# A change to a kernel

A Trainium2 kernel in raw Bass. Each change is traced through the code before it is run; then its result is given, and at the end why.

## The inputs

From the reference program:

~~~python
D_MODEL = 1024
BATCH = 1
SEQ = 256
DEPTH = 2
N_MIXERS = 2
N_RET_LAYERS = (DEPTH + 1) // 2
N_MLA_LAYERS = DEPTH // 2
DN_ALPHA = (2.0 * DEPTH) ** 0.25
DN_BETA = (8.0 * DEPTH) ** -0.25
LN_EPS = 1e-5
ROPE_BASE = 10000.0
RET_HEADS = 4
RET_DK = D_MODEL // RET_HEADS
RET_DV = 2 * RET_DK
RET_HK = RET_HEADS * RET_DK
RET_HV = RET_HEADS * RET_DV
RET_IN = 2 * RET_HK + 2 * RET_HV
RET_CHUNK = 128
MLA_HEADS = 8
MLA_NOPE = 128
MLA_ROPE = 64
MLA_VDIM = 128
MLA_Q_RANK = 384
MLA_KV_RANK = 256
MLA_IN = MLA_Q_RANK + MLA_KV_RANK + MLA_ROPE
MLA_QBLOCK = 128
PEER_HEADS = 8
PEER_NKEYS = 128
PEER_EXPERTS = PEER_NKEYS * PEER_NKEYS
PEER_DKEY = 256
PEER_HALF = PEER_DKEY // 2
PEER_TOPK = 16
PEER_TOKEN_BLOCK = 128
DEPTH_2 = 1
CHUNK = 64
QBLK = 128
MEM_LEN = 256
EPS = 1e-6
POOL_WIDTH = D_MODEL // 4
POOL_GROUPS = 4
POOL_GDIM = POOL_WIDTH // POOL_GROUPS
POOL_WINDOWS = (2, 4, 8, 16)
RWKV_WIDTH = D_MODEL // 4
RWKV_HEAD = 64
RWKV_HEADS = RWKV_WIDTH // RWKV_HEAD
def setup_inputs(seed=0):
    out = dict(first_inputs(seed))
    for name, value in second_inputs(seed + 1).items():
        if name != "x":
            out[name + "_2"] = value
    return out
def setup_inputs(seed=0):
    import zlib
    import numpy as np
    out = dict(_drawn_inputs(seed))
    spreads = {}
    factors = {'ret_gn_g': 8.0,
     'ret_gn_b': 7.889,
     'mla_q_norm': 8.0,
     'mla_kv_norm': 8.0,
     'mix_norm_g_2': 2.836,
     'pool_scale_2': 7.436,
     'rwkv_w2_2': 7.55,
     'rwkv_a0_2': 5.796,
     'rwkv_k_k_2': 6.921,
     'rwkv_k_a_2': 4.163,
     'rwkv_ln_w_2': 8.0,
     'rwkv_ln_b_2': 8.0,
     'diff_q_norm_2': 6.175,
     'diff_k_norm_2': 6.185,
     'diff_lk1_2': 4.37,
     'diff_lk2_2': 4.976,
     'diff_subln_2': 5.862,
     'xa_norm_g_2': 8.0,
     'mem_norm_g_2': 8.0,
     'xa_q_norm_2': 8.0,
     'xa_k_norm_2': 8.0,
     'ffn_norm_g_2': 12.47,
     'ffn_conv_b_2': 17.614}
    for name, (base, spread) in spreads.items():
        noise = np.random.default_rng([zlib.crc32(name.encode()), seed]).standard_normal(out[name].shape)
        drawn = base * np.exp(spread * noise) if base else spread * noise
        out[name] = __import__('jax').numpy.asarray(drawn.astype(out[name].dtype))
    for name, factor in factors.items():
        out[name] = (out[name] * factor).astype(out[name].dtype)
    return out
~~~

## The kernel

This version passes the check below. Parts that the changes do not touch are left out, as marked.

~~~python
from contextlib import ExitStack
import numpy as np
import concourse.bass as bass
from concourse import mybir
F32 = mybir.dt.float32
F32R = mybir.dt.float32r
I32 = mybir.dt.int32
U32 = mybir.dt.uint32
BF16 = mybir.dt.bfloat16
ALU = mybir.AluOpType
ACT = mybir.ActivationFunctionType
AX = mybir.AxisListType.X
P = 128
T = 256
TB = T // P
D = 1024
KD = D // P
# ... lines 18 to 21 left out
SB_AT = 16512
# ... lines 23 to 31 left out
PH, NK, TOPK = 8, 128, 16
HC = 2 * PH
HALF = NK // 2
# ... lines 35 to 48 left out
D_FF = 2816
FF_TILES = D_FF // P
TWO_PI_HI = 6.28125
TWO_PI_LO = float(2 * np.pi - 6.28125)
ROUND = 12582912.0
# ... lines 54 to 59 stand in the diff
FIRST_GROUP = 47
HIDDEN_BANKS = (6, 7, 2, 3)
STORE_LAG = 6
BY_ACT = ("ret_in0", "ret_in1", "ret_in2", "ret_in3", "ret_in4", "ret_in5", "ret_out",
          "slots0", "slots1", "slots2", "slots3", "diff_v", "pool_in", "mix_out",
# ... lines 65 to 85 left out
def weight_plan(phases):
    plan = []
    for phase in phases:
        if phase == "retention":
            for n in range(6):
                plan.append((f"ret_in{n}", rows("ret_w_in", 0, KD, n * 1024, 1024)))
            plan.append(("ret_out", rows("ret_w_out", 0, RET_HV // P, 0, D)))
        if phase.startswith("peer"):
            l = int(phase[-1])
            for n in range(2):
                plan.append((f"{phase}_q{n}", rows("peer_w_q", l, KD, n * 1024, 1024)))
            plan.append((phase + "_u", [("u_turned", l, n, P, ((0, 1024),)) for n in range(NK)]))
            plan.append((phase + "_v", [("peer_v", l, n, P, ((0, 1024),)) for n in range(NK)]))
        if phase == "mla":
            plan.append(("mla_in", rows("mla_w_in", 0, KD, 0, MLA_IN)))
# ... lines 101 to 105 left out
        if phase == "mixers":
            for n in range(4):
                plan.append((f"slots{n}", rows("w_in_2", 0, KD, POOL_W + n * 512, 512)))
            plan.append(("diff_v", rows("w_in_2", 0, KD, POOL_W + 2048, DIFF_W)))
            plan.append(("pool_in", rows("w_in_2", 0, KD, 0, POOL_W)))
            plan.append(("mix_out", [("w_out_2", 0, k * P, P, ((0, D),)) for k in MIX_OUT_ROWS]))
        if phase == "cross":
            for n, w in enumerate(("xa_wk_2", "xa_wq_2", "xa_wv_2", "xa_wo_2")):
                plan.append((w, rows(w, 0, KD, 0, D)))
        if phase == "ffn":
            for n in range(6):
                w = min(4, FF_TILES - 4 * n) * P
                plan.append((f"up{n}", [("ffn_w_up_2", 0, k * P, P, ((n * 512, w), (D_FF + n * 512, w)))
                                        for k in range(KD)]))
# ... lines 120 to 143 left out
    before = np.tile(np.concatenate([s < t, s <= t], 1).astype(np.float32), (2, 1))
# ... lines 145 to 165 left out
def turned(x):
    u = np.asarray(x["peer_u"]).reshape(-1, NK, NK, KD, P)
    keys = np.asarray(x["peer_sub_keys"]).reshape(-1, 2, PH, NK, P)
# ... lines 169 to 176 left out
class Last:
# ... lines 178 to 181 left out
    def mark(self, sem, by=1):
        n = self.counts.setdefault(id(sem), Count())
        self.last = (sem, n.up(by))
        return sem, by
    def set(self, sem, n):
        self.counts[id(sem)] = Count(n)
        self.last = (sem, n)
# ... lines 189 to 198 left out
class Steps:
    def __init__(self, sem, names):
        self.sem, self.names = sem, names
        self.at = {name: i + 1 for i, name in enumerate(names)}
    def of(self, name):
        return self.sem, self.at[name]
# ... lines 205 to 223 left out
def build(nc, x, out, phases=PHASES):
    ctx = ExitStack()
    with ctx:
        def sem(name):
            return ctx.enter_context(nc.semaphore(name))
        ARENA = 32768
        LASTING = TB * D + 2 * P + RING * SLOT + 3072 + 4 * T + 640
        sb = nc.alloc_sbuf_tensor_at("sb", [P, LASTING + ARENA], F32, offset=SB_AT)
# ... lines 232 to 239 left out
        lasting.take(4, T)
        stats = lasting.take(4, 2, 6)
        mv = lasting.take(2, 2)
        var8 = lasting.take(8, 2)
        rstd = lasting.take(16)
# ... lines 245 to 250 stand in the diff
        hT = split_parts.take(2, KD, T)
        hT_bits = nc.alloc_sbuf_tensor_at("hT_bits", [P, 2 * KD * T], F32, offset=SB_AT + 4 * (LASTING + ARENA))
        ring_hi = split_parts.take(SPLIT, SLOT)
        ring_lo = split_parts.take(SPLIT, SLOT)
        halves = nc.alloc_sbuf_tensor_at("halves", [P, 4096], BF16, offset=SB_AT + 4 * pair_at)
        half_parts = Memory(halves, 0, 4096)
        j_onehot = half_parts.take(2, 4, P)
        gate_onehot = half_parts.take(2, 3, 4, P)
        hid = Memory(sb, pair_at + 2560, 768).take(3, T)
# ... lines 260 to 266 stand in the diff
        tile_w = Memory(weights, 0, 3 * 2 * T).take(3, 2, T)
        hidden_kept = [nc.dram_tensor(f"hidden{l}", (NK, P, T), F32, kind="Internal").ap() for l in range(2)]
        second = nc.alloc_sbuf_tensor_at("second", [P, 2 * KD * T], F32R, offset=SB_AT + 4 * LASTING)
        hT2 = Memory(second, 0, 2 * KD * T).take(2, KD, T)
        memory_hi_lo = nc.alloc_sbuf_tensor_at("memory_hi_lo", [P, 2 * KD * T], F32R, offset=SB_AT + 4 * (LASTING + 2048))
        hTm = Memory(memory_hi_lo, 0, 2 * KD * T).take(2, KD, T)
        hid_parts = nc.alloc_sbuf_tensor_at("hid_parts", [P, 2 * FF_TILES * T], F32R, offset=SB_AT + 4 * (LASTING + 16384))
# ... lines 274 to 277 left out
        def ps(b0, n, parts=P):
            return psum[0:parts, b0:b0 + n, :].rearrange("p a b -> p (a b)")
        ring_loaded = [sem(f"ring_loaded{n}") for n in range(RING)]
        chunks_done = sem("chunks_done")
        psum_for_vec, psum_for_act = sem("psum_for_vec"), sem("psum_for_act")
        vec_served, act_served = sem("vec_served"), sem("act_served")
        vec_for_act, act_for_vec = sem("vec_for_act"), sem("act_for_vec")
        vec_for_pe, act_for_pe = sem("vec_for_pe"), sem("act_for_pe")
# ... lines 286 to 291 stand in the diff
        weights_hi, weights_ready = sem("weights_hi"), sem("weights_ready")
        chunk_hi, tile_hi, chunk_split, pool_split = sem("chunk_hi"), sem("tile_hi"), sem("chunk_split"), sem("pool_split")
        keys_loaded = sem("keys_loaded")
        alibi_loaded, norm_loaded = sem("alibi_loaded"), sem("norm_loaded")
        x_loaded, early_loaded = sem("x_loaded"), sem("early_loaded")
        input_loaded, params_loaded, phase_done = sem("input_loaded"), sem("params_loaded"), sem("phase_done")
        mem_loaded = sem("mem_loaded")
        q_taken = []
        stored, out_ready = sem("stored"), sem("out_ready")
        mix_pe, mix_vec, mix_act, mix_pool = sem("mix_pe"), sem("mix_vec"), sem("mix_act"), sem("mix_pool")
# ... lines 302 to 320 left out
        def norm_col(name, l):
            at = sum(2 if n.startswith("ln") else 1 for n in NORMS[:NORMS.index(name)]) + l
            return norm_cols[:, KD * at:KD * (at + 1)]
# ... lines 324 to 336 left out
        for phase in phases:
# ... lines 338 to 357 left out
            if phase.startswith("peer"):
                l = int(phase[-1])
                a["G"] = m.take(NK, T)
# ... lines 361 to 363 left out
                a["s"] = up.take(TB, HC, NK)
                a["s2"], a["cand"], a["cand2"] = up.take(HC, NK), up.take(PH, TOPK * TOPK), up.take(PH, TOPK * TOPK)
# ... lines 366 to 390 left out
            if phase == "mixers":
# ... lines 392 to 416 left out
                a["mem"], a["memT"] = over(bt, TB, D), over(turn, KD, T)
# ... lines 418 to 454 left out
                a["aoff"] = [over(hT_bits[:, w * KD * T + 4 * T:w * KD * T + 8 * T], *B2) for w in range(2)]
                a["Mt"] = over(hT_bits[:, 2 * T:4 * T], 2, 2, P)
                a["y"], a["ysq"] = over(hT_bits[:, KD * T + 2 * T:KD * T + 4 * T], PU, C), over(square[:, 0:512], PU, C)
# ... lines 458 to 473 left out
            if phase == "cross":
# ... lines 475 to 477 left out
                a["kT"], a["qT"] = m.take(KD, T), m.take(KD, T)
# ... lines 479 to 482 left out
            if phase == "ffn":
                a["hn"], a["hid"] = m.take(TB, D), m.take(4, T)
# ... lines 485 to 490 left out
        gates_before, experts_before, peers_before = {}, {}, {}
        for n, phase in enumerate(p for p in phases if p.startswith("peer")):
            gates_before[phase], experts_before[phase], peers_before[phase] = n * GROUPS, n * NK, n
# ... lines 494 to 496 left out
        def stored_by(d0, i):
            return 16 * sum(1 for e in range(d0 + i + 1) if e % NK % 3 == i % 3)
        def loaded_by(d0, i):
            return 16 * ((d0 + i) // 4 + 1)
# ... lines 501 to 503 left out
        def _(sync):
# ... lines 505 to 524 left out
            def keep_hidden(phase, i):
                d0 = experts_before[phase]
                sync.wait_ge(gelu_done, d0 + i + 1)
                sync.dma_start(hidden_kept[int(phase[4])][i], hid[:, i % 3, :]).then_inc(hid_stored[i % 3], 16)
            def fetch_hidden(phase, i):
                d0 = experts_before[phase]
                sync.wait_ge(hid_stored[i % 3], stored_by(d0, i))
                if i < 4:
                    sync.wait_ge(onehots_used, gates_before[phase] + GROUPS)
                else:
                    sync.wait_ge(multiplied, d0 + i - 3)
# ... lines 536 to 576 left out
        for phase in phases:
# ... lines 578 to 631 left out
        def _(pe):
# ... lines 633 to 643 left out
            def passes(o, a, b, first, last):
                for i, (p, q) in enumerate(((0, 0), (0, 1), (1, 0))):
                    mm = pe.matmul(o, a[p], b[q], start=(first and i == 0),
                                   stop=(last and i == 2), skip_group_check=True)
                return mm
            def panel(key, lhs, form, b0, tiles, fed=None, streamed=False, between=None):
                kk = end[key] - begin[key]
                for k in range(kk):
# ... lines 652 to 675 left out
                    mm.then_inc(chunks_done, 1)
# ... lines 677 to 690 left out
            def stream_T(src, first=False):
                hold(range(4))
                for tb in range(TB):
# ... lines 694 to 697 left out
                    for k in range(KD):
# ... lines 699 to 705 left out
            hk = split_of(hT)
            def four_by_four(k):
                return hk(k % KD)
            def pe_retention(a):
# ... lines 710 to 723 left out
                for hd in range(RET_HEADS):
                    for mb in range(TB):
                        for d in range(2):
                            mm = pe.matmul(ps(4 + hd, 1)[:, mb * T:(mb + 1) * T],
                                           a["kT"][:, 2 * hd + d, mb * P:(mb + 1) * P], a["qT"][:, 2 * hd + d, :],
                                           start=(mb == 0 and d == 0), stop=(d == 1), skip_group_check=True)
# ... lines 730 to 762 left out
                panel("ret_out", lambda k: split_of(hT2 if k < KD else hT)(k % KD), "tokens", 4, D, fed=0, between=second_half)
                banks.lend(range(4, 8), "v")
            def pe_peer(phase, a):
# ... lines 766 to 771 left out
                pe.wait_ge(keys_loaded, 32 * (peers_before[phase] + 1))
                for n in range(2):
                    wait_all((q, later)[n])
                    for tb in range(TB):
                        b0 = 4 * (1 - n) + 2 * tb
                        hold([b0, b0 + 1])
                        for i in range(8):
                            mm = pe.matmul(ps(b0 + i // 4, 1)[:, (i % 4) * P:(i % 4 + 1) * P],
                                           a["qT"][:, 8 * n + i, tb * P:(tb + 1) * P], a["keys"][:, n, i * P:(i + 1) * P],
                                           start=(i % 4 == 0), stop=True, skip_group_check=True)
# ... lines 782 to 784 left out
                d0, base = experts_before[phase], gates_before[phase]
                def hidden(i):
                    n, bank = u0 + i, HIDDEN_BANKS[i % 4]
                    arrived(n)
                    if i < 4:
                        hold([bank])
# ... lines 791 to 796 stand in the diff
                                           stop=(k == KD - 1 and w == 2))
                    mm.then_inc(chunks_done, 1)
                def turn_routes():
                    pe.wait_ge(vec_for_pe, to_pe.up())
                    hold([0, 1])
                    for w in range(3):
# ... lines 803 to 807 left out
                def gates(g):
# ... lines 809 to 814 left out
                    for q in range(4):
                        for p in range(3):
                            mm = pe.matmul(ps(4 + buf, 1)[:, q * P:(q + 1) * P], j_onehot[:, buf, q, :],
                                           gate_onehot[:, buf, p, q, :], start=(q == 0 and p == 0), stop=(p == 2),
                                           skip_group_check=True)
                    mm.then_inc(onehots_used, 1)
                for i in range(NK):
# ... lines 822 to 826 left out
                for i in range(NK):
                    n, buf = v0 + i, i % 3
                    arrived(n)
                    pe.wait_ge(weights_ready, d0 + i + 1)
                    v = parts(n)
                    for tb in range(TB):
                        if i == 0:
                            hold([2 * tb, 2 * tb + 1])
                        if i == 0 and tb == 1:
                            pe.wait_ge(gelu_done, d0 + NK)
                        for c in range(2):
                            for w, (p, q) in enumerate(((0, 0), (0, 1), (1, 0))):
                                mm = pe.matmul(ps(2 * tb + c, 1), tile_w[:, buf, p, tb * P:(tb + 1) * P],
                                               v[q][:, c * BANK:(c + 1) * BANK],
                                               start=(i == 0 and w == 0), stop=(i == NK - 1 and w == 2), skip_group_check=True)
                        if i == NK - 1 and tb == 0:
                            mm.then_inc(psum_for_vec, 1)
                    mm.then_inc(chunks_done, 1)
# ... lines 845 to 847 left out
            def pe_mla(a):
# ... lines 849 to 862 left out
                for n in range(2):
                    b0 = 4 * (1 - n)
                    hold(range(b0, b0 + 3))
                    for k in range(3):
# ... lines 867 to 877 left out
                        mm.then_inc(chunks_done, 1)
                    toks += [banks.lend([b0, b0 + 1], "a"), banks.lend([b0 + 2], "v")]
                for n in range(2):
                    b0 = 4 * (1 - n)
                    hold(range(b0, b0 + 4))
                    for k in range(2):
# ... lines 884 to 894 left out
                        mm.then_inc(chunks_done, 1)
# ... lines 896 to 905 left out
                for n in range(2):
                    hold(range(4 * n, 4 * n + 4))
                    for tb in range(TB):
                        for i in range(4):
                            hd = 4 * n + i
                            o = ps(4 * n + 2 * tb + i // 2, 1)[:, (i % 2) * T:(i % 2 + 1) * T]
                            pe.matmul(o, a["qnT"][:, hd, tb * P:(tb + 1) * P], a["knT"][:, hd, :],
                                      start=(i % 2 == 0), stop=False, skip_group_check=True)
                            mm = pe.matmul(o, a["qrT"][:, hd, tb * P:(tb + 1) * P], a["krT"],
                                           start=False, stop=True, skip_group_check=True)
# ... lines 916 to 920 left out
                for n in range(2):
                    wait_all(back[n])
                    hold([2 * n, 2 * n + 1])
                    for i in range(4):
                        for kb in range(TB):
                            mm = pe.matmul(ps(2 * n + i // 2, 1)[:, (i % 2) * T:(i % 2 + 1) * T],
                                           a["v"][:, kb, (4 * n + i) * VDIM:(4 * n + i + 1) * VDIM], a["pT"][n][:, i, kb, :],
                                           start=(i % 2 == 0 and kb == 0), stop=(kb == 1), skip_group_check=True)
# ... lines 929 to 933 left out
            def pe_mixers(a):
# ... lines 935 to 938 left out
                def units(b0, wide, lhs, rhs, us=range(PU), begin_=True, last=True, parts_=P):
                    per, begun = BANK // wide, set()
                    for u in us:
                        b = b0 + u // per
                        mm = pe.matmul(ps(b, 1, parts_)[:, (u % per) * wide:(u % per + 1) * wide], lhs(u), rhs(u),
                                       start=(begin_ and b not in begun), stop=last, skip_group_check=True)
# ... lines 945 to 962 left out
                for w, wt in enumerate(("w2", "a2")):
                    for hb in range(2):
                        mm = pe.matmul(ps(4 + w, 1)[:, hb * T:(hb + 1) * T], a[wt][:, hb * P:(hb + 1) * P], a["zm"][:, 6, :],
                                       start=(hb == 0), stop=True, skip_group_check=True)
                tell(mm, "lora")
                for c in range(NC_):
                    mm = pe.matmul(ps(6 + c // 2, 1, C)[:, (c % 2) * T:(c % 2 + 1) * T], a["zm"][:, 7, c * C:(c + 1) * C], a["g2"],
                                   start=(c % 2 == 0), stop=True, skip_group_check=True)
# ... lines 971 to 979 left out
                for w in range(2):
                    for tb in range(TB):
                        for hd in range(4):
                            at = ((w * TB + tb) * 4 + hd) * 2
                            mm = pe.matmul(ps(1, 1)[:, at:at + 2], a["sq"][:, w, hd, tb * P:(tb + 1) * P], a["each"],
                                           start=(at == 0), stop=True, skip_group_check=True)
# ... lines 986 to 1001 left out
                for hd in range(4):
                    for tb in range(TB):
                        mm = pe.matmul(ps(2 + hd // 2, 1)[:, (hd % 2) * T + tb * P:(hd % 2) * T + (tb + 1) * P],
                                       a["wide"][:, tb, hd, :, :].rearrange("p c v -> p (c v)"), ident, start=(hd % 2 == 0 and tb == 0), stop=True,
                                       skip_group_check=True)
# ... lines 1007 to 1015 left out
                for b in range(1, LEVELS):
# ... lines 1017 to 1055 left out
                    if b == 3:
                        pe.wait_ge(*vec_told.of("sm1"))
                        pe.wait_ge(*pool_told.of("pairs"))
                        for u in range(PU):
                            pe.matmul(ps(1, 1, C)[:, 2 * u:2 * u + 2], chunk("rk")(u), a["each"], start=(u == 0), stop=True,
                                      skip_group_check=True)
# ... lines 1062 to 1236 left out
        def _(vec):
# ... lines 1238 to 1248 left out
            def split_to(end_):
                while n_split.n < min(end_, n_chunks):
# ... lines 1251 to 1258 left out
                    else:
                        vec.wait_ge(ring_loaded[n % RING], 16 * (n // RING + 1))
                        if n >= SPLIT:
                            vec.wait_ge(chunks_done, n - SPLIT + 1)
# ... lines 1263 to 1268 left out
            def panel_done(key):
                split_to(end[key] + SPLIT)
                vec.wait_ge(chunks_done, end[key])
# ... lines 1272 to 1282 left out
            def add_block(key, b0, tb, scale, mark):
                if tb == 0:
                    from_psum()
                else:
                    vec.wait_ge(chunks_done, end[key])
# ... lines 1288 to 1327 left out
            def take_columns(ahead, g=None, b=None):
                for i in range(KD // 2):
                    from_psum()
                    for k in range(2 * i, 2 * i + 2):
# ... lines 1332 to 1334 left out
                        elif b is None:
# ... lines 1336 to 1340 left out
                    hi, lo = (hT[:, w, 2 * i:2 * i + 2, :] for w in range(2))
# ... lines 1342 to 1357 left out
            def feed(key, src, first=0):
                for k in range(first, end[key] - begin[key], 4):
                    if k >= KD:
                        split_to(begin[key] + k - 4 + SPLIT)
                        vec.wait_ge(chunks_done, begin[key] + k - 4)
                    w = min(4, end[key] - begin[key] - k)
                    hi, lo = (hT[:, i, k % KD:k % KD + w, :] for i in range(2))
# ... lines 1365 to 1388 left out
            def vec_retention(a, phase):
# ... lines 1390 to 1486 left out
                turned(hT, 0)
# ... lines 1488 to 1520 left out
            def add_stream(key, b0):
# ... lines 1522 to 1528 left out
                if key != "down":
                    vec.tensor_copy(misc[:, 511:512], iota[:, 0:1]).then_inc(*own.mark(phase_done))
# ... lines 1531 to 1543 left out
            def served():
                return own.mark(vec_served)
            def from_psum():
                vec.wait_ge(psum_for_vec, psum_v.up())
            def rooted(v, scale, eps):
                vec.tensor_scalar(v, v, scale, eps, ALU.mult, ALU.add).then_inc(*own.mark(vec_for_act))
# ... lines 1550 to 1556 stand in the diff
                c, r = a["c"], rstd[:, 0:4]
                vec.wait_ge(act_for_vec, from_act.up())
                vec.tensor_scalar(r[:, 0:2], r[:, 0:2], 1.0 / Q_RANK, LN_EPS, ALU.mult, ALU.add).then_inc(*own.next())
                vec.tensor_scalar(r[:, 2:4], r[:, 2:4], 1.0 / KV_RANK, LN_EPS, ALU.mult, ALU.add).then_inc(*own.mark(vec_for_act))
                raw = ps(4, 4).rearrange("p (b c) -> p b c", b=TB)
                vec.tensor_copy(c[:, :, Q_RANK + KV_RANK:], raw[:, :, Q_RANK + KV_RANK:MLA_IN]).then_inc(*own.next())
# ... lines 1563 to 1584 left out
                take_split(hT[:, 0, 0:5, :], hT[:, 1, 0:5, :], 0, 3, 5 * T)
# ... lines 1586 to 1622 left out
                for n in range(2):
                    from_psum()
                    take_split(hT[:, 0, 4 * n:4 * n + 4, :], hT[:, 1, 4 * n:4 * n + 4, :], 2 * n, 2)
                    vec.tensor_copy(a["tmp"][:, 0, 0:1], iota[:, 0:1]).then_inc(*own.mark(vec_for_pe))
                ln_stream("mla_out", 4, phase, "peer1")
            def vec_mixers(a):
# ... lines 1629 to 1779 left out
                for b in range(1, LEVELS):
# ... lines 1781 to 1804 left out
                    if b == 4:
                        combine(0)
                        done()
                        round_to(hT[:, 0, 0:2, :], a["poolT"]).then_inc(*own.next())
                        done()
                        vec.tensor_tensor(hT[:, 1, 0:2, :], a["poolT"], hT[:, 0, 0:2, :].bitcast(F32), ALU.subtract).then_inc(*tell("poolhT"))
# ... lines 1811 to 1858 left out
                round_to(hT[:, 0, 4:8, :], full4).then_inc(*own.next())
                done()
                vec.tensor_tensor(hT[:, 1, 4:8, :], full4, hT[:, 0, 4:8, :].bitcast(F32), ALU.subtract).then_inc(*tell("diff"))
# ... lines 1862 to 1879 left out
                round_to(hT[:, 0, 2:4, :], a["rT"]).then_inc(*own.next())
                done()
                vec.tensor_tensor(hT[:, 1, 2:4, :], a["rT"], hT[:, 0, 2:4, :].bitcast(F32), ALU.subtract).then_inc(*tell("rwkv"))
# ... lines 1883 to 1885 left out
            def vec_cross(a, phase):
# ... lines 1887 to 1916 left out
                vec.wait_ge(chunks_done, end["xa_wq_2"])
# ... lines 1918 to 1928 left out
                vec.tensor_copy(misc[:, 510:511], iota[:, 0:1]).then_inc(*own.mark(vec_for_act))
# ... lines 1930 to 1948 left out
                vec.wait_ge(chunks_done, end["xa_wv_2"])
                vec.tensor_copy(a["v"][:, 1, :], ps(2, 2)).then_inc(*served())
                more(1, "xa_wo_2")
                for half in range(2):
                    part = slice(4 * half, 4 * half + 4)
                    vec.wait_ge(act_for_vec, from_act.up())
                    vec.tensor_tensor(hT[:, 1, part, :], ps(4 + 2 * half, 2).rearrange("p (k t) -> p k t", t=T),
                                      hT[:, 0, part, :].bitcast(F32), ALU.subtract).then_inc(*served())
                    done()
                    vec.tensor_copy(misc[:, 509:510], iota[:, 0:1]).then_inc(*own.mark(vec_for_pe))
                add_stream("xa_wo_2", 0)
            def vec_ffn(a):
                vec.wait_ge(params_loaded, loads["ffn"])
                for n in range(6):
# ... lines 1963 to 1982 left out
                    hid_ = a["hid"][:, 0:w, :]
# ... lines 1984 to 2002 left out
            def vec_peer(a, phase):
                first_u, first_v = begin[phase + "_u"], begin[phase + "_v"]
                d0, base, G = experts_before[phase], gates_before[phase], a["G"]
# ... lines 2006 to 2086 left out
                def onehots(g):
                    buf = g % 2
                    if g >= 2:
                        vec.wait_ge(onehots_used, base + g - 1)
                    for q in range(4):
                        t = 4 * g + q
                        vec.tensor_scalar(j_onehot[:, buf, q, :], iota_half, routes[:, 1, t:t + 1], None, ALU.is_equal).then_inc(
                            *own.next())
                        for p in range(3):
# ... lines 2096 to 2101 stand in the diff
                def weigh(i):
                    vec.wait_ge(weights_hi, d0 + i + 1)
                    vec.tensor_tensor(tile_w[:, i % 3, 1, :], G[:, i, :], tile_w[:, i % 3, 0, :].bitcast(F32),
                                      ALU.subtract).then_inc(*own.mark(weights_ready))
# ... lines 2106 to 2111 stand in the diff
                        vec.wait_ge(act_for_vec, from_act.up())
                    if i == TURN_AFTER + 1:
                        take_routes()
                    for g in group_after.get(i + 2, []):
                        onehots(g)
                    k = i + 3 - NK
                    if 0 <= k < NK:
# ... lines 2119 to 2121 left out
                    if 0 <= k + 1 < NK:
                        apply_gates(k + 1)
                n_split.n = first_v + NK
                own.last = (chunk_split, split_count[first_v + NK - 1])
# ... lines 2126 to 2148 left out
        def _(act):
# ... lines 2150 to 2160 left out
            def hi_to(end_):
                while ahead.n < end_:
# ... lines 2163 to 2165 left out
                    if n >= SPLIT:
                        act.wait_ge(chunks_done, n - SPLIT + 1)
                    act.activation(ring_hi[0:k, n % SPLIT, 0:wide], ring[0:k, n % RING, 0:wide], ACT.Copy).then_inc(tile_hi, 1)
# ... lines 2169 to 2174 left out
            def copy_turned(dst, b0, nb=2):
                act.wait_ge(psum_for_act, psum_a.up())
                act.activation(dst.rearrange("p a b -> p (a b)"), ps(b0, nb), ACT.Copy).then_inc(*own.mark(act_served))
# ... lines 2178 to 2183 left out
            def act_retention(a):
# ... lines 2185 to 2198 left out
                for n, b0 in enumerate((4, 0, 0, 0)):
# ... lines 2200 to 2207 left out
                    act.wait_ge(chunks_done, end[key])
                    dst = (a["v"], a["g"])[n // 2][:, :, (n % 2) * 1024:(n % 2 + 1) * 1024]
                    for tb in range(TB):
                        i = act.activation(dst[:, tb, :], ps(b0 + 2 * tb, 2), ACT.Copy if n < 2 else ACT.Silu)
# ... lines 2212 to 2217 left out
            def tell_vec():
                done()
                act.activation(misc[:, 508:509], iota[:, 0:1], ACT.Copy).then_inc(*own.mark(act_for_vec))
# ... lines 2221 to 2224 left out
            def act_mla(a):
                act.wait_ge(chunks_done, end["mla_in"])
# ... lines 2227 to 2232 left out
                for key, dst in (("mla_uq", "qnT"), ("mla_ukv", "knT")):
                    for n in range(2):
                        act.wait_ge(chunks_done, end[f"{key}{n}"])
                        act.activation(a[dst][:, 4 * n:4 * n + 4, :].rearrange("p a b -> p (a b)"), ps(4 * (1 - n), 2),
                                       ACT.Copy).then_inc(*own.mark(act_served))
                act.wait_ge(psum_for_act, psum_a.up())
                act.activation(a["qrT"].rearrange("p a b -> p (a b)"), ps(4, 4, ROPE), ACT.Copy).then_inc(*own.mark(act_served))
# ... lines 2240 to 2249 left out
            def act_mixers(a):
# ... lines 2251 to 2260 left out
                def apart(dst, src, name):
                    for w, d in enumerate(dst):
                        act.activation(d, src(w), ACT.Copy).then_inc(*(tell(name) if w else own.next()))
# ... lines 2264 to 2267 left out
                def slots(n, b0, dst, name):
                    hi_to(end[f"slots{n}"] + 2)
                    act.wait_ge(chunks_done, end[f"slots{n}"])
                    act.activation(dst, ps(b0, 2).rearrange("p (s t) -> p s t", t=T), ACT.Copy).then_inc(*tell(name))
# ... lines 2272 to 2286 left out
                act.activation(a["qk"][:, 0], ps(0, 2).rearrange("p (s t) -> p s t", t=T), ACT.Copy).then_inc(*tell("q"))
# ... lines 2288 to 2308 left out
                act.wait_ge(chunks_done, end["diff_v"])
                act.activation(a["pv"][:, :, POOL_W:], ps(5, 3).rearrange("p (b c) -> p b c", c=BANK)[:, 0::2, :], ACT.Copy).then_inc(*tell("dv"))
# ... lines 2311 to 2317 left out
                act.activation(a["wide"], bcast(a["qki"][:, 1], 4, C), ACT.Copy).then_inc(*tell("wide"))
# ... lines 2319 to 2324 left out
                act.wait_ge(chunks_done, end["pool_in"])
                act.activation(a["pv"][:, :, 0:POOL_W], ps(1, 3).rearrange("p (b c) -> p b c", c=BANK)[:, 0::2, 0:POOL_W], ACT.Copy).then_inc(*tell("pl"))
                from_pe("bT")
                act.activation(a["RB"][:, :, P:], ps(4, 2).rearrange("p (u t) -> p u t", t=P), ACT.Copy).then_inc(*tell("bT"))
                hi_to(end["pool_in"] + 3)
                def levels(b):
                    for half, us in zip("AB", HALVES):
                        from_pe(f"X{b}{half}")
                        act.activation(a["X"][:, us[0]:us[-1] + 1, :], ps(6 + us[0] // 4, 1).rearrange("p (u t) -> p u t", t=P),
                                       ACT.Copy).then_inc(*tell(f"X{b}{half}"))
# ... lines 2335 to 2343 left out
                act.activation(flat(a["kT"]), ps(0, 2), ACT.Copy).then_inc(*tell("kT"))
# ... lines 2345 to 2348 left out
                act.activation(flat(a["d"]), ps(0, 2, C), ACT.Copy).then_inc(*tell("d"))
# ... lines 2350 to 2356 left out
                act.activation(a["AkV"], ps(0, 1).rearrange("p (u v) -> p u v", u=PU), ACT.Copy).then_inc(*tell("AkV"))
# ... lines 2358 to 2362 left out
                act.activation(a["G1"][:, 4:, :].rearrange("p (b two) t -> p b two t", two=2), av(6, 2)[:, :, :, 0:P], ACT.Copy).then_inc(*tell("G1B"))
                from_vec_("G1A")
                act.activation(a["U0"].rearrange("p (b two) v -> p b two v", two=2), av(4, 4)[:, :, :, P:], ACT.Copy).then_inc(*tell("U0"))
                exps(3)
                from_pe("pT")
                for i in range(2):
                    act.activation(a["pT"][:, 2 * i:2 * i + 2].rearrange("p h k t -> p (h k t)"), ps(2 * i, 2), ACT.Copy).then_inc(
# ... lines 2370 to 2378 left out
                def mem_half(half, b0):
                    from_pe(f"memT{half}")
                    gains_ = norm_col("mem_norm_g_2", 0)
                    for k in range(4 * half, 4 * half + 4):
                        act.activation(a["memT"][:, k, :], ps(b0 + k % 4 // 2, 1)[:, (k % 2) * T:(k % 2 + 1) * T], ACT.Copy,
# ... lines 2384 to 2386 left out
                    act.activation(hTm[:, 0, part, :], a["memT"][:, part, :], ACT.Copy).then_inc(*tell(f"mem{half}"))
                hi_to(begin["mix_out"] + 5)
                mem_half(0, 6)
                hi_to(begin["mix_out"] + 7)
                from_pe("gT")
                for w in range(2):
                    act.activation(a["rT"][w * C:(w + 1) * C].rearrange("p h (c t) -> p (h c) t", c=NC_), columns4(4)(w), ACT.Copy).then_inc(
                        *(tell("rT") if w else own.next()))
# ... lines 2395 to 2401 stand in the diff
                    return v.rearrange("p b h -> p (b h)")[:, i:i + 1]
                hi_to(wk + 3)
                root(rstd[:, 0:1])
                hi_to(wk + 4)
                root(rstd[:, 1:2])
                hi_to(end["xa_wk_2"] + 2)
                act.wait_ge(chunks_done, end["xa_wk_2"])
# ... lines 2409 to 2416 left out
                for i in range(KD):
                    act.activation(a["kT"][:, i, :], ps(4 + i // 2, 1)[:, (i % 2) * T:(i % 2 + 1) * T], ACT.Copy,
                                   scale=a["cols"][:, 0, i % 2:i % 2 + 1]).then_inc(*(own.mark(act_served) if i == 7 else own.next()))
                hi_to(end["xa_wq_2"] + 2)
                act.wait_ge(chunks_done, end["xa_wq_2"])
                act.activation(a["qT"][:, 4:8, :].rearrange("p a b -> p (a b)"), ps(2, 2), ACT.Copy).then_inc(*own.mark(act_served))
# ... lines 2423 to 2443 left out
                act.wait_ge(chunks_done, end["xa_wv_2"])
                act.activation(a["v"][:, 0, :], ps(0, 2), ACT.Copy).then_inc(*own.mark(act_served))
                hi_to(end["xa_wv_2"] + 3)
                for half in range(2):
                    act.wait_ge(psum_for_act, psum_a.up())
                    act.activation(hT[:, 0, 4 * half:4 * half + 4, :], ps(4 + 2 * half, 2).rearrange("p (k t) -> p k t", t=T),
                                   ACT.Copy).then_inc(*own.mark(act_for_vec))
                hi_to(end["xa_wo_2"] + 2)
            def act_ffn(a):
                hi_to(begin["up0"] + 2)
                roots()
                for n in range(6):
# ... lines 2456 to 2459 left out
                    act.activation(v, v, ACT.Gelu).then_inc(*own.mark(act_for_vec))
                hi_to(end["down"])
            def act_peer(a, phase):
                first_u, first_v = begin[phase + "_u"], begin[phase + "_v"]
                d0, base, G = experts_before[phase], gates_before[phase], a["G"]
                def round_tile(n):
                    act.wait_ge(ring_loaded[n % RING], 16 * (n // RING + 1))
                    act.wait_ge(chunks_done, n - SPLIT + 1)
                    act.activation(ring_hi[:, n % SPLIT, :], ring[:, n % RING, :], ACT.Copy).then_inc(tile_hi, 1)
                def score_half(n, tb):
                    act.wait_ge(psum_for_act, psum_a.up())
                    act.activation(a["s"][:, tb, 8 * n:8 * n + 8, :].rearrange("p a b -> p (a b)"),
                                   ps(4 * (1 - n) + 2 * tb, 2), ACT.Copy).then_inc(*own.mark(act_served))
                def place(g):
# ... lines 2474 to 2479 stand in the diff
                    act.wait_ge(chunks_done, first_u + i + 1)
                    act.activation(hid[:, i % 3, :], ps(HIDDEN_BANKS[i % 4], 1)[:, 0:T], ACT.Gelu).then_inc(gelu_done, 1)
                def weigh(i):
                    act.wait_ge(multiplied, d0 + i + 1)
                    if i >= 3:
                        act.wait_ge(chunks_done, first_v + i - 2)
                    act.activation(tile_w[:, i % 3, 0, :], G[:, i, :], ACT.Copy).then_inc(weights_hi, 1)
                act.wait_ge(chunks_done, end[phase + "_q1"])
                act.activation(a["qT"][:, 12:16, :].rearrange("p a b -> p (a b)"), ps(2, 2), ACT.Copy).then_inc(*own.mark(act_served))
                round_tile(first_u)
                score_half(0, 0)
                score_half(0, 1)
                round_tile(first_u + 1)
                score_half(1, 0)
                score_half(1, 1)
                round_tile(first_u + 2)
# ... lines 2496 to 2503 stand in the diff
                        place(g)
                    if 0 <= i + 3 - NK < NK:
                        weigh(i + 3 - NK)
                    if i == NK + 24:
                        act.wait_ge(weights_ready, d0 + 8)
# ... lines 2509 to 2554 left out
~~~

## The check

Each version is built for the chip and then run in the instruction-level simulator with its race detector on. The run must end, and the outputs must be finite and agree with the reference within bounds. A version can fail by a data race, a semaphore race, a deadlock, NaN or inf, wrong values, a read of memory that it has not written, or a refusal by the build. The simulator fills memory that was never written with NaN and refuses most reads of bytes that still belong to an earlier tile. The race detector takes semaphore waits and drains, with what follows from them, as order. Queue order serves between TensorE's matmuls and transposes, except in the row-tile case below; on another engine it does not order a compute instruction's write after an earlier compute instruction's read, whatever the distance. It also counts as data races, when nothing orders them, two engines on one PSUM bank and 32-partition quadrant, reads included; two matmuls from different row tiles of one tiling mode into one bank and quadrant; and two Pool instructions in which different Q7 cores both read or both write the same 16 partitions, the cores being counted from each operand's start partition. A wait on an engine's compute instruction covers its earlier compute instructions. Most reads of SBUF or PSUM bytes last written under another tensor's name are refused, padding included.

## Change 1, to the kernel above

~~~diff
--- before.py
+++ after.py
@@ -54,6 +54,7 @@
 PI_IN = 3.1415925
 LOWEST = -3.0e38
 BY_POOL = 48
+WIDE_FROM = 48
 EXP_AFTER = 42
 TURN_AFTER = 44
 ANGLES_AT = 128 + 64
@@ -245,6 +246,7 @@
         misc_at = lasting.at
         misc = lasting.take(512)
         norm_cols = misc[:, 128:128 + KD * (2 * 4 + 4)]
+        small_sum = misc[:, 228:228 + T]
         rounded = nc.alloc_sbuf_tensor_at("rounded", [P, 2 * KD * T + 2 * SPLIT * SLOT], F32R,
                                           offset=SB_AT + 4 * (LASTING + ARENA))
         split_parts = Memory(rounded, 0, 2 * KD * T + 2 * SPLIT * SLOT)
@@ -260,7 +262,7 @@
         full = Memory(sb, pair_at + 2560, 512).take(2, T)
         routes = Memory(sb, pair_at + 2048, 512).take(2, T)
         gate_parts = Memory(sb, pair_at + 3328, 768).take(3, T)
-        small = nc.alloc_sbuf_tensor_at("small", [P, P], BF16, offset=SB_AT + 4 * (misc_at + 276))
+        small = nc.alloc_sbuf_tensor_at("small", [P, P], BF16, offset=SB_AT + 4 * (misc_at + 4))
         iota_half = Memory(small, 0, P).take(P)
         hid_back = Memory(sb, pair_at, 1024).take(4, T)
         weights = nc.alloc_sbuf_tensor_at("weights", [P, 3 * 2 * T], F32R, offset=SB_AT + 4 * (pair_at + 1024))
@@ -286,6 +288,7 @@
         vec_step, act_step, pool_step = sem("vec_step"), sem("act_step"), sem("pool_step")
         onehots_made, onehots_used = sem("onehots_made"), sem("onehots_used")
         gates_placed = sem("gates_placed")
+        summed, small_out = sem("summed"), sem("small_out")
         gelu_done, multiplied = sem("gelu_done"), sem("multiplied")
         hid_stored = [sem(f"hid_stored{n}") for n in range(3)]
         hid_loaded = [sem(f"hid_loaded{n}") for n in range(4)]
@@ -791,6 +794,14 @@
                     else:
                         pe.wait_ge(gelu_done, d0 + i - 3)
                     u = parts(n)
+                    if i >= WIDE_FROM:
+                        for k in range(KD):
+                            pe.matmul(ps(bank, 1).rearrange("p (q t) -> p q t", q=2), u[0][:, k * P:(k + 1) * P], hT[:, :, k, :],
+                                      start=(k == 0), stop=False, skip_group_check=True)
+                            mm = pe.matmul(ps(bank, 1)[:, 0:T], u[1][:, k * P:(k + 1) * P], hT[:, 0, k, :], start=False,
+                                           stop=(k == KD - 1), skip_group_check=True)
+                        mm.then_inc(chunks_done, 1)
+                        return
                     for k in range(KD):
                         for w, (p, q) in enumerate(((0, 0), (0, 1), (1, 0))):
                             mm = pe.matmul(ps(bank, 1)[:, 0:T], u[p][:, k * P:(k + 1) * P], hT[:, q, k, :], start=(k == 0 and w == 0),
@@ -1550,7 +1561,7 @@
                 vec.wait_ge(act_for_vec, from_act.up())
                 vec.reciprocal(v, v).then_inc(*own.next())
                 done()
-            top8, sum8 = misc[:, 256:264], misc[:, 264:272]
+            top8, sum8 = misc[:, 100:108], misc[:, 108:116]
             def vec_mla(a, phase):
                 half = ROPE // 2
                 panel_done("mla_in")
@@ -2096,6 +2107,10 @@
                             vec.tensor_scalar(gate_onehot[:, buf, p, q, :], iota_half, routes[:, 0, t:t + 1],
                                               gate_parts[:, p, t:t + 1], ALU.is_equal, ALU.mult).then_inc(
                                 *(own.mark(onehots_made) if q == 3 and p == 2 else own.next()))
+                def add_halves(i):
+                    vec.wait_ge(small_out, wide_before + i - WIDE_FROM + 1)
+                    vec.tensor_tensor(hid[:, i % 3, :], small_sum, ps(HIDDEN_BANKS[i % 4], 1)[:, 0:T], ALU.add).then_inc(*own.mark(summed))
+                wide_before = (NK - WIDE_FROM) * peers_before[phase]
                 def apply_gates(i):
                     vec.wait_ge(hid_loaded[i % 4], loaded_by(d0, i))
                     vec.tensor_tensor(G[:, i, :], G[:, i, :], hid_back[:, i % 4, :], ALU.mult).then_inc(*own.mark(multiplied))
@@ -2106,6 +2121,8 @@
                 for i in range(BY_POOL - 3, 2 * NK):
                     if i + 3 < 2 * NK:
                         lower_tile(first_u + i + 3)
+                    if WIDE_FROM <= i < NK:
+                        add_halves(i)
                     if i == ANGLES_AT and phase == "peer0":
                         mla_angles(A["mla"])
                     if i == ANGLES_AT + 8 and phase == "peer0":
@@ -2395,7 +2412,7 @@
                 hi_to(begin["mix_out"] + 8)
                 mem_half(1, 4)
                 hi_to(end["mix_out"] + 2)
-            sum8_ = misc[:, 264:272]
+            sum8_ = misc[:, 108:116]
             def act_cross(a):
                 wk, wq, wv = begin["xa_wk_2"], begin["xa_wq_2"], begin["xa_wv_2"]
                 def col8(v, i):
@@ -2474,6 +2491,17 @@
                     act.wait_ge(onehots_used, base + g + 1)
                     act.activation(G[:, :, 4 * g:4 * g + 4], ps(4 + g % 2, 1).rearrange("p (q i) -> p i q", q=4),
                                    ACT.Copy).then_inc(gates_placed, 1)
+                wide_before = (NK - WIDE_FROM) * peers_before[phase]
+                def small_half(i):
+                    if wide_before + i > WIDE_FROM:
+                        act.wait_ge(summed, wide_before + i - WIDE_FROM)
+                    if i >= 3:
+                        act.wait_ge(hid_stored[i % 3], stored_by(d0, i - 3))
+                    act.wait_ge(chunks_done, first_u + i + 1)
+                    act.activation(small_sum, ps(HIDDEN_BANKS[i % 4], 1)[:, T:2 * T], ACT.Copy).then_inc(small_out, 1)
+                def wide_hidden(i):
+                    act.wait_ge(summed, wide_before + i - WIDE_FROM + 1)
+                    act.activation(hid[:, i % 3, :], hid[:, i % 3, :], ACT.Gelu).then_inc(gelu_done, 1)
                 def hidden(i):
                     if i >= 3:
                         act.wait_ge(hid_stored[i % 3], stored_by(d0, i - 3))
@@ -2496,8 +2524,14 @@
                 for i in range(2 * NK):
                     if i + 3 < 2 * NK:
                         round_tile(first_u + i + 3)
-                    if i < NK:
+                    if i < WIDE_FROM:
                         hidden(i)
+                    elif i < NK:
+                        small_half(i)
+                        if i > WIDE_FROM:
+                            wide_hidden(i - 1)
+                        if i == NK - 1:
+                            wide_hidden(i)
                     if i == EXP_AFTER:
                         in_place(a["ijg"][:, 2].rearrange("p b h k -> p (b h k)"), ACT.Exp)
                     for g in group_after.get(i, []):
~~~

### Trace

1. Hunks in order.
- New constant `WIDE_FROM = 48`, equal to `BY_POOL`.
- `small_sum = misc[:, 228:484]`.
- `small` (BF16 [P,128], 64 words) moves from misc words 276..340 to 4..68.
- New semaphores `summed` and `small_out`.
- PE `hidden(i)`, i >= 48: per k, a 512-column matmul of `u[0]` against `hT[:, :, k, :]`, then one of `u[1]` into columns 0:T.
- `top8`/`sum8` go to misc 100:108 and 108:116.
- Vector gets `add_halves(i)`, called for 48 <= i < 128.
- `sum8_` on act goes to 108:116.
- Act gets `small_half` and `wide_hidden`; its loop is split at 48, with the gelu of i-1 after the copy of i.

2. Layout of misc. `norm_cols` is 128 to 128 + 8*12 = 224, and `small_sum` is 228..484. The printed flag words 508..511 lie past it. `small` at 4..68, `top8` at 100..108 and `sum8` at 108..116 are disjoint from one another and below 128. The old places 276..340 and 256..272 lie inside `small_sum`, hence the moves. Both engines use 108:116 for sum8. The offset `4 * (misc_at + 4)` is a multiple of 4. `iota_half` is written and read under `small`; its 64 words meet no printed use of misc. Other uses of misc and the write of iota are in left-out lines, so nothing more can be claimed for those bytes.

3. Are the wide matmuls right? Output `ps(bank,1)` as (2, 256) fp32 is 512 columns, one 2 KiB bank; the moving operand is [P, 2, 256], 512 elements, the limit. Columns 0:T get hi*hi and T:2T get hi*lo. The second matmul adds lo*hi to 0:T. That is the old trio (0,0), (0,1), (1,0) split over halves. At k=0 `start` clears the bank's bits and the write sets all 512 columns. The k=0 `u[1]` matmul has start=False and finds the bits set, so it adds; k=7 does likewise. The Trainium skill's PSUM page says exactly this of bits, and that last_mm has no observable effect, so columns T:2T lacking a `stop` lose nothing; `skip_group_check` is given too.

4. Do the other 256 columns hold another user's data? The hidden banks are 6, 7, 2, 3. Gates use `ps(4 + buf, 1)`, banks 4 and 5; route turning holds 0 and 1. Four hiddens per bank were already held at i < 4. No clash.

5. Bank reuse and collisions, i=48 (bank 6). PE waits `gelu_done >= d0+45`, i.e. gelu 44, the last reader of bank 6. For i=52 PE waits d0+49, gelu 48. That gelu waits `summed` for 48, which follows the vector read, which waits `small_out` for 48, which follows act's read of T:2T. Both readers precede the write. Act and vector read one bank, but `vec.wait_ge(small_out, ...)` orders them. When act copies 49 the vector may read 48: banks 7 and 6. Last trip: banks 2 and 3 (i=126, 127) go to the V sums at tb=1 behind `gelu_done, d0 + NK`, which now covers the vector reads as well.

6. `small_sum` reuse. At i=49, peer0: 0+49 > 48, wait `summed >= 1`, the add of 48. At i=127: `summed >= 79`. In peer1 `wide_before` = 80, so i=48 waits `summed >= 80`, all of peer0. The vector waits `small_out >= 1` at i=48 and 80 at i=127; in peer1, 81 to 160. Each semaphore has one incrementing engine and grows monotonically, so no early satisfaction is visible.

7. `hid[:, i % 3, :]`. Could the add overwrite a slot still being stored? `small_half` waits `hid_stored[i % 3]` for i-3 before its copy, and the vector waits for that copy. The store itself waited on gelu i-3, so the write-after-write is ordered too. Gelu reads after `summed >= wide_before + i - 47`; the store waits `gelu_done, d0 + i + 1`. In-place Gelu already appears in the ffn. Closed.

8. Operands: `add_halves` takes one SBUF and one PSUM input and writes fp32 to SBUF, with a single PSUM tensor input. Act reads PSUM and writes SBUF. All are legal. `wide_before` on the vector is assigned before the first call.

9. Tracker side effect: `own.mark(summed)` makes `done()` wait on a later vector instruction. That wait covers the earlier ones, so nothing is lost.

10. Deadlock, middle trip i=80. Vector does `lower_tile(+83)`, then the add of 80, which needs act's copy of 80, which needs chunk 80 and the sum of 79. Chunk 80 needs gelu 76, issued at act's trip 77, needing the sum of 76. Vector `onehots` for trip i+2 needs group g-2 used; PE's gates there need hidden of about trip i, whose inputs are older. PE's loop order is left out, but every new dependency points to a trip no later than the present one. Act at trip 81 waits for the sum of 80, after `round_tile` of 84; the vector's add of 80 needs tile 83 only. No cycle.

11. Last trips. At i=124 the vector adds 124 before `apply_gates(0)`. Act 125 copies 125, does gelu 124, then `weigh(0)`, which waits `multiplied` from vector trip 124. Vector 125 adds 125, weighs 0, applies 1. Act 127 does gelu 126, copy 127 and gelu 127; the last needs vector trip 127, behind `apply_gates(2)` in trip 126, which waits for `fetch_hidden(2)`. That fetch waits for store 2 and for all onehots, neither of which needs gelu 127.

12. Does the sync queue place that fetch behind `keep_hidden(127)`? The slack there shrank by one trip: fetch 0 may now not stand behind keep 125. The interleaving is left out; `STORE_LAG = 6` suggests stores trail loads by six, and gelu j now needs tile j+4 loaded, which six covers. No printed line makes a cycle.

13. Weighing. No certain fault is found. The riskiest access is the two-engine read of one hidden bank with PE's rewrite four trips later, closed by `vec.wait_ge(small_out, ...)` and gelu's wait on `summed`. What remains is hidden use of misc words 4..68 or 228..484, and the sync order at the tail. The forecast is a pass.

Verdict before the run: it passes the check (chance of passing: 77 in 100).

### Result

The version passed the check. It also gave the right result on a Trainium2 chip.

## Why change 1 passed

A near version deadlocked:

~~~text
DeadlockException: Deadlock detected!
simulate(): machine quiescent with 43 timeline(s) still parked — deadlock:
  core 0 I-21946: parked on SemWait { wait: SyncWait { sync_type: semaphore, id: 132, ant_name: Some("tile_hi"), wait_mode: sem_ge_imm, wait_value: Some(196), wait_reg: None }, receive_overhead_ns: 7 }
  core 0 I-28062: parked on SemWait { wait: SyncWait { sync_type: semaphore, id: 103, ant_name: Some("chunks_done"), wait_mode: sem_ge_imm, wait_value: Some(209), wait_reg: None }, receive_overhead_ns: 8 }
[cut]
~~~

From that version to this one:

~~~diff
--- before.py
+++ after.py
@@ -2527,9 +2527,10 @@
                     if i < WIDE_FROM:
                         hidden(i)
-                    elif i <= NK:
-                        if i < NK:
-                            small_half(i)
+                    elif i < NK:
+                        small_half(i)
                         if i > WIDE_FROM:
                             wide_hidden(i - 1)
+                        if i == NK - 1:
+                            wide_hidden(i)
                     if i == EXP_AFTER:
                         in_place(a["ijg"][:, 2].rearrange("p b h k -> p (b h k)"), ACT.Exp)
~~~

The fragile place is the end of the wide part. At `if i == 0 and tb == 1:` PE waits `pe.wait_ge(gelu_done, d0 + NK)` inside V chunk 0, so that chunk cannot finish before gelu 127.

In peer0 the counts are 48 + 16 + 16 = 80 for `first_u`, so `first_v` is 208. Act's trip 128 opens with `round_tile` of tile 80 + 131 = 211, which waits `chunks_done, n - SPLIT + 1`. The message's 209 then gives `SPLIT` = 3, and count 209 is exactly V chunk 0.

The near version ran `wide_hidden(127)` in trip 128, behind that wait. Act waited for V chunk 0, and V chunk 0 waited for gelu 127. The parked `chunks_done` 209 fits this. The parked `tile_hi` 196 is likely a reader of tile 211's high half; the message does not name the engine.

Here `if i == NK - 1: wide_hidden(i)` puts gelu 127 in trip 127. That trip's `round_tile` takes tile 210 and waits for 208, the last U chunk. The vector's `add_halves(127)` stands behind `lower_tile` of tile 210, already rounded. No cycle remains. The rule comes from the code's queue order and waits; the message confirms it.

The trace in hindsight. The forecast was right, but step 11 closed the tail only partly: it put gelu 127 in trip 127 yet never compared it with trip 128's `round_tile` and PE's `gelu_done, d0 + NK`, the cycle that decided the near version. Step 5 quoted that PE wait for bank reuse only.

Step 4 is false in "Four hiddens per bank were already held at i < 4": the first four hiddens hold one bank each. Step 5 is false in "When act copies 49 the vector may read 48": `small_half(49)` first waits for `summed` of 48, so the vector has finished that read, as step 6 itself says. Step 11 lists gelu 126 before copy 127, but `small_half(i)` comes before `wide_hidden(i - 1)` in the code. Step 12 is false for the last trip in "gelu j now needs tile j+4 loaded": gelu 127 stands behind tile 130, j+3.

Step 2 (misc words) and step 12 (sync order) rested on left-out lines. The pass in the simulator, and the right result on the chip, show no failure from either.

To carry over. When a step is delayed by one loop trip, check the last one: whether the queue's next trip opens with a wait on work that itself waits for the delayed step.
